# Input-projection weight loads moved ahead into the normalisation stage, a rebased semaphore count in the mixer finish stage, and small tidying of layout constants and block counts

A Trainium2 kernel in raw Bass, reviewed for correctness before it was run.

## The reference

~~~python
import math
import jax
import jax.numpy as jnp
from jax import lax
import numpy as np
D_MODEL = 1024
BATCH = 1
SEQ = 1024
DEPTH = 2
GRID_W = 64
CTX_LEN = 256
N_GROUPS = 4
GROUP_W = D_MODEL // N_GROUPS
MIX_W = N_GROUPS * GROUP_W
N_H = 4
HEAD_DIM = GROUP_W // N_H
ROT_DIM = HEAD_DIM // 2
ROPE_THETA = 10000.0
Q_BLOCK = 128
DIFF_QK = HEAD_DIM // 2
MLA_Q_RANK = D_MODEL // 4
MLA_KV_RANK = D_MODEL // 8
MLA_NOPE = HEAD_DIM
MLA_ROPE = ROT_DIM
GLA_DK = HEAD_DIM // 2
GLA_GATE_RANK = 16
GLA_GATE_NORM = 16.0
RET_DK = HEAD_DIM // 2
CHUNK = 64
FFN_HIDDEN = -(-8 * D_MODEL // (3 * 256)) * 256
RMS_EPS = 1e-6
IN_SIZES = (
    N_H * 2 * DIFF_QK, N_H * 2 * DIFF_QK, N_H * HEAD_DIM,
    MLA_Q_RANK, MLA_KV_RANK, MLA_ROPE,
    N_H * GLA_DK, N_H * GLA_DK, N_H * HEAD_DIM, N_H * HEAD_DIM,
    GLA_GATE_RANK, GLA_GATE_RANK,
    N_H * RET_DK, N_H * RET_DK, N_H * HEAD_DIM, N_H * HEAD_DIM,
)
IN_WIDTH = sum(IN_SIZES)
IN_SPLITS = tuple(int(s) for s in np.cumsum(IN_SIZES)[:-1])
kernel_name = 'hybrid_parallel_group_dit_trunk'
def rms_norm(x, g):
    xf = x.astype(jnp.float32)
    y = xf * lax.rsqrt(jnp.mean(xf * xf, axis=-1, keepdims=True) + RMS_EPS)
    return (y * g.astype(jnp.float32)).astype(x.dtype)
def modulate(h, shift, scale):
    return h * (1.0 + scale) + shift
def axial_rope(rows, rot_dim):
    row = jnp.repeat(jnp.arange(rows, dtype=jnp.float32), GRID_W)
    col = jnp.tile(jnp.arange(GRID_W, dtype=jnp.float32), rows)
    n_freq = rot_dim // 4
    freqs = ROPE_THETA ** (-jnp.arange(n_freq, dtype=jnp.float32) / n_freq)
    ang = jnp.concatenate([row[:, None] * freqs, col[:, None] * freqs], axis=-1)
    return jnp.cos(ang), jnp.sin(ang)
def apply_rope(t, cos, sin):
    t1, t2 = jnp.split(t, 2, axis=-1)
    c, s = cos[:, None, :], sin[:, None, :]
    return jnp.concatenate([t1 * c - t2 * s, t1 * s + t2 * c], axis=-1).astype(t.dtype)
def attend(q, k, v, map_w):
    s = jnp.einsum('bqhmd,bkhmd->bhmqk', q, k).astype(jnp.float32)
    p = jax.nn.softmax(s, axis=-1)
    w = jnp.einsum('bhmqk,mh->bhqk', p, map_w.astype(jnp.float32))
    return jnp.einsum('bhqk,bkhd->bqhd', w.astype(v.dtype), v)
def blocked_attend(q, k, v, map_w):
    B, Lq = q.shape[:2]
    qb = q.reshape((B, Lq // Q_BLOCK, Q_BLOCK) + q.shape[2:]).swapaxes(0, 1)
    ob = lax.map(lambda qi: attend(qi, k, v, map_w), qb)
    return ob.swapaxes(0, 1).reshape((B, Lq) + ob.shape[3:])
def _chunks(t):
    B, L, H, d = t.shape
    return t.reshape(B, L // CHUNK, CHUNK, H, d).transpose(1, 0, 3, 2, 4)
def _unchunk(t):
    n, B, H, C, d = t.shape
    return t.transpose(1, 0, 3, 2, 4).reshape(B, n * C, H, d)
def gla_chunk_scan(q, k, v, log_a, state0):
    causal = jnp.tril(jnp.ones((CHUNK, CHUNK), dtype=bool))[:, :, None]
    def step(S, blk):
        qc, kc, vc, ac = blk
        b = jnp.cumsum(ac, axis=2)
        rel = jnp.where(causal, b[:, :, :, None, :] - b[:, :, None, :, :], -jnp.inf)
        scores = jnp.einsum('bhid,bhjd,bhijd->bhij', qc, kc, jnp.exp(rel))
        b_end = b[:, :, -1:, :]
        o = (jnp.einsum('bhij,bhje->bhie', scores, vc)
             + jnp.einsum('bhid,bhde->bhie', qc * jnp.exp(b), S))
        S_new = (jnp.exp(b_end)[:, :, 0, :, None] * S
                 + jnp.einsum('bhjd,bhje->bhde', kc * jnp.exp(b_end - b), vc))
        return S_new, o
    S_fin, out = lax.scan(step, state0, (_chunks(q), _chunks(k), _chunks(v), _chunks(log_a)))
    return _unchunk(out).astype(v.dtype), S_fin
def retention_chunk_scan(q, k, v, log_gamma, state0):
    pos = jnp.arange(CHUNK, dtype=jnp.float32)
    rel = pos[:, None] - pos[None, :]
    decay_in = jnp.exp(jnp.where(rel >= 0, rel * log_gamma[:, None, None], -jnp.inf))
    decay_q = jnp.exp((pos[None, :] + 1.0) * log_gamma[:, None])[None, :, :, None]
    decay_k = jnp.exp((CHUNK - 1.0 - pos[None, :]) * log_gamma[:, None])[None, :, :, None]
    decay_chunk = jnp.exp(CHUNK * log_gamma)[None, :, None, None]
    def step(S, blk):
        qc, kc, vc = blk
        inner = jnp.einsum('bhid,bhjd->bhij', qc, kc) * decay_in
        o = (jnp.einsum('bhij,bhje->bhie', inner, vc)
             + jnp.einsum('bhid,bhde->bhie', qc, S) * decay_q)
        S_new = decay_chunk * S + jnp.einsum('bhjd,bhje->bhde', kc * decay_k, vc)
        return S_new, o
    S_fin, out = lax.scan(step, state0, (_chunks(q), _chunks(k), _chunks(v)))
    return _unchunk(out).astype(v.dtype), S_fin
def bidirectional_scan(scan, ctx_in, lat_in, with_ctx):
    def rev(t):
        return jnp.flip(t, 1) if t.ndim == 4 else t
    qc, kc, vc, dcf, dcb = ctx_in
    ql, kl, vl, dlf, dlb = lat_in
    s0 = jnp.zeros((qc.shape[0], qc.shape[2], qc.shape[3], vc.shape[3]), jnp.float32)
    oc_f, sc_f = scan(qc, kc, vc, dcf, s0)
    oc_b, sc_b = scan(rev(qc), rev(kc), rev(vc), rev(dcb), s0)
    ol_f, _ = scan(ql, kl, vl, dlf, sc_f)
    ol_b, _ = scan(rev(ql), rev(kl), rev(vl), rev(dlb), sc_b)
    o_ctx = (oc_f + rev(oc_b)) if with_ctx else None
    return o_ctx, ol_f + rev(ol_b)
def diff_attention(p_ctx, p_lat, rope, lam_vecs, sub_g, lambda_init, with_ctx):
    def prep(q, k, v, rotate):
        B, L = q.shape[:2]
        q = q.reshape(B, L, 2 * N_H, DIFF_QK)
        k = k.reshape(B, L, 2 * N_H, DIFF_QK)
        if rotate:
            q, k = apply_rope(q, *rope), apply_rope(k, *rope)
        return (q.reshape(B, L, N_H, 2, DIFF_QK) * DIFF_QK ** -0.5,
                k.reshape(B, L, N_H, 2, DIFF_QK),
                v.reshape(B, L, N_H, HEAD_DIM))
    lq1, lk1, lq2, lk2 = lam_vecs.astype(jnp.float32)
    lam = jnp.exp(jnp.sum(lq1 * lk1)) - jnp.exp(jnp.sum(lq2 * lk2)) + lambda_init
    map_w = jnp.stack([jnp.ones((N_H,), jnp.float32), jnp.broadcast_to(-lam, (N_H,))])
    def finish(o):
        return (rms_norm(o, sub_g) * (1.0 - lambda_init)).reshape(o.shape[0], o.shape[1], GROUP_W)
    qc, kc, vc = prep(*p_ctx, False)
    ql, kl, vl = prep(*p_lat, True)
    o_lat = blocked_attend(ql, jnp.concatenate([kc, kl], 1), jnp.concatenate([vc, vl], 1), map_w)
    o_ctx = finish(attend(qc, kc, vc, map_w)) if with_ctx else None
    return o_ctx, finish(o_lat)
def latent_attention(p_ctx, p_lat, rope, q_g, kv_g, w_uq, w_ukv, with_ctx):
    scale = (MLA_NOPE + MLA_ROPE) ** -0.5
    def prep(q_c, kv_c, k_r, rotate):
        B, L = q_c.shape[:2]
        q = (rms_norm(q_c, q_g) @ w_uq).reshape(B, L, N_H, MLA_NOPE + MLA_ROPE)
        kv = (rms_norm(kv_c, kv_g) @ w_ukv).reshape(B, L, N_H, MLA_NOPE + HEAD_DIM)
        q_nope, q_rope = q[..., :MLA_NOPE], q[..., MLA_NOPE:]
        k_nope, v = kv[..., :MLA_NOPE], kv[..., MLA_NOPE:]
        k_rope = k_r[:, :, None, :]
        if rotate:
            q_rope, k_rope = apply_rope(q_rope, *rope), apply_rope(k_rope, *rope)
        k_rope = jnp.broadcast_to(k_rope, (B, L, N_H, MLA_ROPE))
        q = jnp.concatenate([q_nope, q_rope], -1)[:, :, :, None, :] * scale
        k = jnp.concatenate([k_nope, k_rope], -1)[:, :, :, None, :]
        return q, k, v
    map_w = jnp.ones((1, N_H), jnp.float32)
    qc, kc, vc = prep(*p_ctx, False)
    ql, kl, vl = prep(*p_lat, True)
    o_lat = blocked_attend(ql, jnp.concatenate([kc, kl], 1), jnp.concatenate([vc, vl], 1), map_w)
    def flat(o):
        return o.reshape(o.shape[0], o.shape[1], GROUP_W)
    o_ctx = flat(attend(qc, kc, vc, map_w)) if with_ctx else None
    return o_ctx, flat(o_lat)
def gated_linear_attention(p_ctx, p_lat, w_gate, b_gate, out_g, with_ctx):
    def prep(q, k, v, r, g_f, g_b):
        B, L = q.shape[:2]
        gates = [jax.nn.log_sigmoid((g @ w_gate[d] + b_gate[d]).astype(jnp.float32))
                 .reshape(B, L, N_H, GLA_DK) / GLA_GATE_NORM for d, g in enumerate((g_f, g_b))]
        return (q.reshape(B, L, N_H, GLA_DK) * GLA_DK ** -0.5, k.reshape(B, L, N_H, GLA_DK),
                v.reshape(B, L, N_H, HEAD_DIM), gates[0], gates[1]), r
    def finish(o, r):
        B, L = o.shape[:2]
        return (rms_norm(o, out_g) * jax.nn.silu(r).reshape(B, L, N_H, HEAD_DIM)).reshape(B, L, GROUP_W)
    ctx_in, r_c = prep(*p_ctx)
    lat_in, r_l = prep(*p_lat)
    o_ctx, o_lat = bidirectional_scan(gla_chunk_scan, ctx_in, lat_in, with_ctx)
    return (finish(o_ctx, r_c) if with_ctx else None), finish(o_lat, r_l)
def retention(p_ctx, p_lat, rope, decay_logits, out_g, with_ctx):
    log_gamma = jax.nn.log_sigmoid(decay_logits.astype(jnp.float32))
    def prep(q, k, v, g, rotate):
        B, L = q.shape[:2]
        q = q.reshape(B, L, N_H, RET_DK)
        k = k.reshape(B, L, N_H, RET_DK) * RET_DK ** -0.5
        if rotate:
            q, k = apply_rope(q, *rope), apply_rope(k, *rope)
        return (q, k, v.reshape(B, L, N_H, HEAD_DIM), log_gamma[0], log_gamma[1]), g
    def finish(o, g):
        B, L = o.shape[:2]
        return (rms_norm(o, out_g) * jax.nn.silu(g).reshape(B, L, N_H, HEAD_DIM)).reshape(B, L, GROUP_W)
    ctx_in, g_c = prep(*p_ctx, False)
    lat_in, g_l = prep(*p_lat, True)
    o_ctx, o_lat = bidirectional_scan(retention_chunk_scan, ctx_in, lat_in, with_ctx)
    return (finish(o_ctx, g_c) if with_ctx else None), finish(o_lat, g_l)
def hybrid_mixer(hc, hl, rope, lambda_init, with_ctx, w_in, diff_lam, diff_norm,
                 mla_q_norm, mla_kv_norm, mla_w_uq, mla_w_ukv,
                 gla_w_gate, gla_b_gate, gla_norm, ret_decay, ret_norm, w_out):
    pc = jnp.split(hc @ w_in, IN_SPLITS, axis=-1)
    pl = jnp.split(hl @ w_in, IN_SPLITS, axis=-1)
    dc, dl = diff_attention(pc[0:3], pl[0:3], rope, diff_lam, diff_norm, lambda_init, with_ctx)
    mc, ml = latent_attention(pc[3:6], pl[3:6], rope, mla_q_norm, mla_kv_norm, mla_w_uq, mla_w_ukv, with_ctx)
    gc, gl = gated_linear_attention(pc[6:12], pl[6:12], gla_w_gate, gla_b_gate, gla_norm, with_ctx)
    rc, rl = retention(pc[12:16], pl[12:16], rope, ret_decay, ret_norm, with_ctx)
    out_l = jnp.concatenate([dl, ml, gl, rl], axis=-1) @ w_out
    out_c = (jnp.concatenate([dc, mc, gc, rc], axis=-1) @ w_out) if with_ctx else None
    return out_c, out_l
def swiglu(h, w_in, w_out):
    gate, up = jnp.split(h @ w_in, 2, axis=-1)
    return (jax.nn.silu(gate) * up) @ w_out
def setup_inputs(seed: int = 0) -> dict:
    key = jax.random.key(seed)
    ks = jax.random.split(key, 22)
    def nrm(k, shape, s):
        return jax.random.normal(k, shape, jnp.float32) * s
    eps = 2.0 ** (-5.0 - np.arange(N_H))
    ret_logit = jnp.asarray(np.log((1.0 - eps) / eps).astype(np.float32))
    return {
        'x': nrm(ks[0], (BATCH, SEQ, D_MODEL), 1.0),
        'c': nrm(ks[1], (BATCH, D_MODEL), 1.0),
        'ctx': nrm(ks[2], (BATCH, CTX_LEN, D_MODEL), 1.0),
        'c_ctx': nrm(ks[3], (D_MODEL,), 1.0),
        'ada_w': nrm(ks[4], (DEPTH, D_MODEL, 6 * D_MODEL), 0.5 * D_MODEL ** -0.5),
        'ada_b': nrm(ks[5], (DEPTH, 6 * D_MODEL), 0.02),
        'norm_g': 1.0 + nrm(ks[6], (DEPTH, 4, D_MODEL), 0.02),
        'w_in': nrm(ks[7], (DEPTH, D_MODEL, IN_WIDTH), D_MODEL ** -0.5),
        'diff_lam': nrm(ks[8], (DEPTH, 4, DIFF_QK), 0.1),
        'diff_norm': 1.0 + nrm(ks[9], (DEPTH, HEAD_DIM), 0.02),
        'mla_q_norm': 1.0 + nrm(ks[10], (DEPTH, MLA_Q_RANK), 0.02),
        'mla_kv_norm': 1.0 + nrm(ks[11], (DEPTH, MLA_KV_RANK), 0.02),
        'mla_w_uq': nrm(ks[12], (DEPTH, MLA_Q_RANK, N_H * (MLA_NOPE + MLA_ROPE)), MLA_Q_RANK ** -0.5),
        'mla_w_ukv': nrm(ks[13], (DEPTH, MLA_KV_RANK, N_H * (MLA_NOPE + HEAD_DIM)), MLA_KV_RANK ** -0.5),
        'gla_w_gate': nrm(ks[14], (DEPTH, 2, GLA_GATE_RANK, N_H * GLA_DK), GLA_GATE_RANK ** -0.5),
        'gla_b_gate': nrm(ks[15], (DEPTH, 2, N_H * GLA_DK), 0.1),
        'gla_norm': 1.0 + nrm(ks[16], (DEPTH, HEAD_DIM), 0.02),
        'ret_decay': ret_logit + nrm(ks[17], (DEPTH, 2, N_H), 0.01),
        'ret_norm': 1.0 + nrm(ks[18], (DEPTH, HEAD_DIM), 0.02),
        'w_out': nrm(ks[19], (DEPTH, MIX_W, D_MODEL), MIX_W ** -0.5),
        'ffn_w_in': nrm(ks[20], (DEPTH, D_MODEL, 2 * FFN_HIDDEN), D_MODEL ** -0.5),
        'ffn_w_out': nrm(ks[21], (DEPTH, FFN_HIDDEN, D_MODEL), FFN_HIDDEN ** -0.5),
    }
def reference(x, c, ctx, c_ctx, ada_w, ada_b, norm_g, w_in, diff_lam, diff_norm,
              mla_q_norm, mla_kv_norm, mla_w_uq, mla_w_ukv, gla_w_gate, gla_b_gate,
              gla_norm, ret_decay, ret_norm, w_out, ffn_w_in, ffn_w_out):
    rows = x.shape[1] // GRID_W
    rope = axial_rope(rows, ROT_DIM)
    s_lat = jax.nn.silu(c)
    s_ctx = jax.nn.silu(c_ctx)
    xl, xc = x, ctx
    for l in range(DEPTH):
        with_ctx = l < DEPTH - 1
        lambda_init = 0.8 - 0.6 * math.exp(-0.3 * l)
        mod_l = jnp.split((s_lat @ ada_w[l] + ada_b[l])[:, None, :], 6, axis=-1)
        mod_c = jnp.split(s_ctx @ ada_w[l] + ada_b[l], 6, axis=-1)
        g = norm_g[l]
        hl = modulate(rms_norm(xl, g[0]), mod_l[0], mod_l[1])
        hc = modulate(rms_norm(xc, g[0]), mod_c[0], mod_c[1])
        mc, ml = hybrid_mixer(hc, hl, rope, lambda_init, with_ctx, w_in[l], diff_lam[l], diff_norm[l],
                              mla_q_norm[l], mla_kv_norm[l], mla_w_uq[l], mla_w_ukv[l],
                              gla_w_gate[l], gla_b_gate[l], gla_norm[l], ret_decay[l], ret_norm[l], w_out[l])
        xl = xl + mod_l[2] * rms_norm(ml, g[1])
        hl = modulate(rms_norm(xl, g[2]), mod_l[3], mod_l[4])
        xl = xl + mod_l[5] * rms_norm(swiglu(hl, ffn_w_in[l], ffn_w_out[l]), g[3])
        if with_ctx:
            xc = xc + mod_c[2] * rms_norm(mc, g[1])
            hc = modulate(rms_norm(xc, g[2]), mod_c[3], mod_c[4])
            xc = xc + mod_c[5] * rms_norm(swiglu(hc, ffn_w_in[l], ffn_w_out[l]), g[3])
    return xl
_drawn_inputs = setup_inputs
def setup_inputs(seed=0):
    import zlib
    import numpy as np
    out = dict(_drawn_inputs(seed))
    spreads = {}
    factors = {'diff_lam': 5.914,
     'diff_norm': 8.0,
     'mla_q_norm': 8.0,
     'mla_kv_norm': 8.0,
     'gla_b_gate': 5.286,
     'gla_norm': 8.0,
     'ret_norm': 8.0}
    for name, (base, spread) in spreads.items():
        noise = np.random.default_rng([zlib.crc32(name.encode()), seed]).standard_normal(out[name].shape)
        drawn = base * np.exp(spread * noise) if base else spread * noise
        out[name] = jnp.asarray(drawn.astype(out[name].dtype))
    for name, factor in factors.items():
        out[name] = (out[name] * factor).astype(out[name].dtype)
    return out
~~~

## The kernel before

This version passed the check below.

Parts that the change does not touch are left out, as marked.

~~~python
from contextlib import ExitStack
import concourse.bass as bass
from concourse import mybir
F32 = mybir.dt.float32
F32R = mybir.dt.float32r
ALU = mybir.AluOpType
ACT = mybir.ActivationFunctionType
AX = mybir.AxisListType
P = 128
BANK = 512
D = 1024
KD = D // P
CTX, LAT = 256, 1024
N = CTX + LAT
NT = N // P
CT = CTX // P
DEPTH = 2
NH = 4
HD = 64
DK = 32
QR, KVR = 256, 128
MQ = HD + DK
GR = 16
CH = 64
NC = N // CH
CC = CTX // CH
HID = 2816
KH = HID // P
EPS = 1e-6
GATE_NORM = 16.0
LIMIT = 80.0
SIZES = (("dq", 256), ("dk", 256), ("dv", 256), ("mq", QR), ("mkv", KVR), ("mr", DK), ("gq", 128), ("gk", 128),
         ("gv", 256), ("gr", 256), ("gf", GR), ("gb", GR), ("rq", 128), ("rk", 128), ("rv", 256), ("rg", 256))
COL = {}
IN_W = 0
# ... lines 36 to 38 left out
IN_CHUNKS = 8
IN_C = IN_W // IN_CHUNKS
ADA_FIRST = 2 * KD
ADA_M = BANK // P
ADA_T = 2
MAPS = 3 * NH
OUTS = 2 * NH
R_H = 0
R_A = KD * N
R_QKD = R_A
R_GR = R_QKD + 4 * N
R_QM = R_GR + 4 * N
R_KM = R_QM + 4 * N
R_VM = R_KM + 4 * N
R_VD = R_VM + NT * 256
R_GZ = R_VD + NT * 256
R_B = R_GZ + 2 * N
H_LO, H_HI = R_H, R_A
ARENA = 50048
MIX_LO, MIX_HI = R_H, ARENA - KD * N
FFN_T = BANK
ACT_HI = R_A + KD * N
ACT_LO = ACT_HI + KH * FFN_T
W_AT = ACT_LO + KH * FFN_T
UNIT = KH // 2 * P
def lambda_init(layer):
    import math
    return 0.8 - 0.6 * math.exp(-0.3 * layer)
def build(nc, t):
    ctx = ExitStack()
    with ctx:
        def sb(name, shape):
            return ctx.enter_context(nc.sbuf_tensor(name, shape, F32))
        made = {}
        def sem(name):
            if name not in made:
                made[name] = ctx.enter_context(nc.semaphore(name))
            return made[name]
        proj = nc.dram_tensor("proj", [N, IN_W], F32).ap()
        att = nc.dram_tensor("att", [N, 512], F32).ap()
        scans = nc.dram_tensor("scans", [2, N, 512], F32).ap()
        xdram = nc.dram_tensor("xdram", [P, KD, N], F32).ap()
        sb("arena", [P, ARENA])
        arena_at = nc.sbuf_base - 4 * ARENA
        placed = {}
        def region(start, *dims, parts=P, dtype=F32):
            size = 1
            for d in dims:
                size *= d
            assert start + size <= ARENA
            key = (start, size, dtype is F32R)
            if key not in placed:
                name = f"{'part' if dtype is F32R else 'region'}_{start}_{size}"
                placed[key] = nc.alloc_sbuf_tensor_at(name, [P, size], dtype, offset=arena_at + 4 * start)
            a = placed[key][0:parts, :]
            if len(dims) == 2:
                a = a.rearrange("p (a b) -> p a b", a=dims[0])
            if len(dims) == 3:
                a = a.rearrange("p (a b c) -> p a b c", a=dims[0], b=dims[1])
            if len(dims) == 4:
                a = a.rearrange("p (a b c d) -> p a b c d", a=dims[0], b=dims[1], c=dims[2])
            return a
        def region_r(start, *dims):
            return region(start, *dims, dtype=F32R)
        psum = ctx.enter_context(nc.psum_tensor("psum", [P, 8 * BANK], F32))
# ... lines 104 to 142 left out
        def handover(who, eng):
            turn[who] += 1
            eng.drain().then_inc(sem("stage_done"), 1)
            eng.wait_ge(sem("stage_done"), 5 * turn[who])
        def first_token(layer, last_part):
            return CTX if last_part and layer == DEPTH - 1 else 0
        def spans(c0):
            return [(c, min(BANK, N - c)) for c in range(c0, N, BANK)]
        def streams(c0):
            return ([(1, 0, CTX)] if c0 == 0 else []) + [(0, CTX, N)]
        Y1 = R_A + KD * N
        X_AT = R_A + 2 * KD * N
        NORMS = [dict(y=None, pre=0, layer=0, c0=0)]
        for _l in range(DEPTH):
            NORMS.append(dict(y=Y1, gate=2, gain=1, pre=3, layer=_l, c0=first_token(_l, True)))
            NORMS.append(dict(y=R_H, gate=5, gain=3, pre=0 if _l < DEPTH - 1 else None, layer=_l,
                              c0=first_token(_l, True)))
        for _n in NORMS:
            _n["pre_layer"] = _n["layer"] + (_n.get("gate") == 5)
        sq_count, read_count, rs_count = [], [], []
        _a = _b = _c = 0
        for _n in NORMS:
            sq_count.append(_a)
            read_count.append(_b)
            rs_count.append(_c)
            _a += KD * (_n["pre"] is not None)
            _b += KD * (_n["pre"] is not None) + (_n["y"] is not None)
            _c += (_n["y"] is not None) + (_n["pre"] is not None)
        SQ_SUM, SQ_NEW = H_HI, H_HI + N
        N_SQ, N_TMP, N_RS = X_AT + KD * N, X_AT + (KD + 2) * N, X_AT + (KD + 4) * N
        WIN_LO, WIN_HI, WIN_OUT = Y1, Y1 + 2 * KD * IN_C, Y1 + 4 * KD * IN_C
        assert WIN_OUT + NT * IN_C <= R_B
        def blocks(l):
            b = [(a, n) for a, n in spans(first_token(l, True))]
            before = len(spans(0)) if l else 0
            return [(before + j, a, n) for j, (a, n) in enumerate(b)]
        def back(l, block=None):
            j = 0 if block is None else block[0] - (len(spans(0)) if l else 0) + 1
            done = (l * len(spans(0)) + l + j)
            mixers = l + (j > 0)
            units = KD * (2 * done - mixers)
            if block is None:
                c0 = first_token(l, True)
                return 1, KD, (MIX_HI, MIX_LO), Y1, R_A + 2 * N, units, KD * done, c0, N - c0
            return 2, KH // 2, (ACT_HI, ACT_LO), R_H, W_AT, units, KD * done, block[1], block[2]
        def unit_slots(w_at, block, size):
            second = w_at + 5 * size if block is None else H_HI + 2 * N if block[1] + block[2] == N else w_at
            return [w_at, second], [w_at + (1 + i) * size for i in range(2)], [w_at + (3 + i) * size for i in range(2)]
        assert W_AT + 5 * UNIT <= ARENA
        assert R_A + 2 * N + 6 * KD * P <= Y1
        WF = [[W_AT + (3 * half + i) * KD * P for i in range(3)] for half in range(2)]
        SILU_AT = W_AT + 6 * KD * P
        assert SILU_AT + FFN_T <= ARENA
        SCANS = ((0, CC), (CC, NC))
        def in_turn(x, d, a, b):
# ... lines 198 to 208 left out
        T_IN = [region(R_H + s * IN_W, IN_W) for s in range(2)]
        T_RD, T_RM, T_RR = take(16, DK), [take(1, DK) for _ in range(2)], take(8, DK)
        T_S = [(take(n, DK), take(n, DK)) for n in (16, 1, 8, NH)]
        T_QN = [take(3, P) for _ in range(2)]
        T_QNT, T_GT = take(3, P), take(P, parts=2 * GR)
        T_G = [region(lam_at + 6 * DK + s * (2 * P + 2 * GR), 2 * P + 2 * GR) for s in range(2)]
        T_MQ, T_MK = take(NH, MQ), take(NH, MQ)
        def in_steps(eng, count, parts):
# ... lines 217 to 222 left out
            for t in range(peeled):
                step(t, t % 2, t)
            with eng.Fori(peeled // 2, count // 2) as u:
                for s in range(2):
                    step(2 * u + s, s, None)
            for t in range(count, count + lag):
                step(t, t % 2, t)
        T_SS = sb("ss", [P, 2])
        T_RS = sb("rs", [P, 2])
        assert _at[0] <= R_A
        E = [region(R_H + d * 4 * N, NC, 4, CH) for d in range(2)]
        KS, KDE, QD, QS = range(4)
        R_O = R_B
        RESET = region(R_B, N)
        R_T = R_B + NC * 256
        T1, T2, T3 = (region(R_T + i * N, N) for i in range(3))
        _at[0] = R_T
        R_V = R_T
        _at[0] += 4 * 256
        V = [[region(R_V + (2 * d + p) * 256, NH * HD, parts=CH) for p in range(2)] for d in range(2)]
        EST = [[take(3, CH) for p in range(2)] for d in range(2)]
        QBD = [[take(NH, CH) for p in range(2)] for d in range(2)]
        SCM = [take(NH, CH, parts=CH) for d in range(2)]
        UM = [take(NH, HD) for d in range(2)]
        STATE = [take(NH * HD) for d in range(2)]
        KDT = [take(P, parts=CH) for d in range(2)]
        _at[0] = R_H
        A_QM = take(NH, P, parts=MQ)
        A_P = [take(N) for _ in range(4)]
        A_PT = [take(NT, P) for _ in range(2)]
        A_CM, A_NM, A_L, A_LS = take(3), take(MAPS), take(MAPS, 2), take(MAPS)
        A_RL, A_SC, A_NL = take(OUTS), take(NH), take(NH)
        STACK = 3 * DK
        K_STACK = [region_r(at, NH, N)[0:STACK] for at in (R_GR, R_GZ)]
        A_OUT = region(R_GZ + NH * N, NT, OUTS * HD)
        Q_AT = R_GZ + NH * N + NT * OUTS * HD
        Q_STACK = region_r(Q_AT, 2, NH, P)[0:STACK]
        Q_HI = Q_AT + 2 * NH * P
        assert Q_HI + 2 * N <= ARENA
        K_HI, K_LO = R_H, R_H + 2 * N
        assert _at[0] <= R_A
        TURNED = 3 * BANK
        def score_pieces(nk):
            return [(c, w, 1, c > 0) for c, w in spans(0)] if nk == NT else [(0, CTX, 3, True)]
        def exp_parts(nk):
            return (0, BANK, N) if nk == NT else (0, P, CTX)
        JOIN_AT = {6: 4, 8: 5, 10: 6}
        VALUES_AT = {3: 0, 4: 1, 5: 2, 6: 3, 8: 4, 10: 5}
        TURN_AT = {2: 0, 3: 1, 4: 2, 5: 3, 7: 4, 9: 5, 11: 6}
        LATE_JOIN_AT = {0: 7}
        LATE_VALUES_AT = {0: 6, 2: 7}
        LATE_TURN_AT = {1: 7}
        def att_tiles(eng, count, step):
# ... lines 276 to 278 left out
            def tile(i, first):
                for m in range(MAPS):
                    own = [(i, now[m]) if m in now else None for now, _ in tables]
                    step(m, i, *own if first else [b or a for a, b in zip(own, late(m, i))])
            tile(0, True)
            with eng.Fori(1, count) as i:
                tile(i, False)
            for m in range(3):
# ... lines 287 to 290 left out
        F_HM = [take(D) for _ in range(2)]
        F_SB = [take(512) for _ in range(2)]
        F_G = [take(512) for _ in range(2)]
        F_SG = [take(512) for _ in range(2)]
        F_SQ, F_OUTG = take(D), take(D)
        F_SS, F_RS = take(16), [take(16) for _ in range(2)]
        ADA_ROWS0 = region(R_B, ADA_FIRST * P, parts=2)
        F_ADA = [take(ADA_T, KD, BANK) for _ in range(2)]
        F_ROWS = take(ADA_T * BANK, parts=2)
        def fin_loop(l):
            return (0, NT, 0) if l == 0 else (CT, NT - CT, NT // 2)
        FREE = {
            "pe": dict(rows_made=2, rows_turned=1, in_made1=10, turned1=2, made2=1, turned3=1, o_made0=2, o_made1=2,
                       u_made0=1, u_made1=1, turned=4, pv_made=2, fin_turned=2, yb_made=2, gate_made=1,
                       up_made=1),
            "act": dict(rows_kept=1, in_kept0=2, qn_ready=2, kept12=1, mk_ready=1, kept7=1, kd_kept0=1, kd_kept1=1, o_kept0=1,
                        o_kept1=1, exp_done=1, head_done=1, pt_act=1, fin_kept_a=2, fin_rs=1, yb_kept=2,
                        silu_done=1, proj_out=16),
            "dve": dict(ada_kept=1, in_kept1=2, roped=2, kept0=1, mq_ready=1, kept6=1, scm_ready0=1,
                        scm_ready1=1, pt_dve=1, att_kept=2, fin_kept_v=2, fin_ss=1, wb_ready=2, sq_added=1,
                        wf_ready0=1, wf_ready1=1, up_done=1, fin_ready=1),
        }
        def free(who, eng):
            for name, n in FREE[who].items():
                eng.sem_inc(sem(name), n)
        block = ctx.enter_context(nc.Block())
        @block.sync
        def _(sp):
            for dst, name in ((ident, "c_ident"), (rope, "c_rope"), (heads, "c_heads"), (causal, "c_causal"),
                              (rel, "c_rel"), (steps, "c_steps"), (sil_in, "cond")):
                sp.dma_start(dst[:], t[name]).then_inc(sem("const_in"), 16)
            for dst, name in ((gains, "norm_g"), (ada_b, "ada_b")):
                sp.dma_start(dst[:], t[name]).then_inc(sem("const_in"), 16)
            def first_modulation():
                for c in range(ADA_FIRST // ADA_M):
                    sp.dma_start(region(R_H + c * ADA_M * D, ADA_M * D), t["ada_w"][c]).then_inc(sem(f"ada0_in{c}"), 16)
                handover("sp", sp)
            def small(l):
                for dst, src in ((wuq, t["w_uq"][l]), (wukv, t["w_ukv"][l]), (bgate[:], t["b_gate"][l]),
                                 (qnorm[:], t["q_norm"][l]), (kvnorm[:], t["kv_norm"][l]),
                                 (dec_in[:, 8:10], t["decay_col"][l]), (lam_v, t["lam"][l].partition_broadcast(P)),
                                 (dec_in[:, 0:8], t["decay"][l].partition_broadcast(P))):
                    sp.dma_start(dst, src).then_inc(sem("small_in"), 16)
                sp.wait_ge(sem("wgate_zero"), l + 1)
                for d in range(2):
                    sp.dma_start(wgate[d * GR:(d + 1) * GR, d, :], t["w_gate"][l, :, d, :]).then_inc(sem("small_in"), 16)
            def norm(i):
                n = NORMS[i]
                c0 = n["c0"]
                src = t["x"] if i <= 1 else xdram
                for k in range(KD):
                    sp.dma_start(region(X_AT, KD, N)[:, k, c0:N], src[:, k, c0:N]).then_inc(sem(f"x_in{k}"), 16)
                if n["y"] is not None:
                    last = n["pre"] is None
                    for k in range(KD):
                        sp.wait_ge(sem("x_new"), (i - 1) * KD + k + 1)
                        xk = region(X_AT, KD, N)[:, k, c0:N]
                        dst = t["out"][:, k, :] if last else xdram[:, k, c0:N]
                        sp.dma_start(dst, xk).then_inc(sem("x_out"), 16)
                    sp.wait_ge(sem("x_out"), 16 * KD * i)
                handover("sp", sp)
            def project(l):
                small(l)
                with sp.Fori(0, IN_CHUNKS // 2) as u:
                    for s in range(2):
                        sp.wait_ge(sem("in_made1"), l * 40 + u * 10 + 5 * (s + 1))
                        sp.dma_start(region(WIN_LO + s * KD * IN_C, KD * IN_C),
                                     t["w_in"][l, 2 * u + s]).then_inc(sem(f"win_in{s}"), 16)
                handover("sp", sp)
            def prepare(l):
                sp.dma_start(region(R_VD, NT, 256), proj.rearrange("(t p) c -> p t c", p=P)[:, :, COL["dv"]:COL["dv"] + 256]
                             ).then_inc(sem("vd_in"), 16)
                with sp.Fori(0, NT // 2) as u:
                    for s in range(2):
                        for read in ("roped", "qn_ready"):
                            sp.wait_ge(sem(read), l * NT + 2 * u + s + 1)
                        row = proj.rearrange("(t p) c -> p t c", p=P)[:, 2 * u + s, :]
                        sp.dma_start(region(R_H + s * IN_W, IN_W), row).then_inc(sem(f"tile_in{s}"), 16)
                        sp.wait_ge(sem("turned1"), l * NT + 2 * u + s + 1)
                        sp.dma_start(T_G[s][:, 0:2 * P], row[:, COL["gq"]:COL["gq"] + 2 * P]).then_inc(sem(f"g_in{s}"), 16)
                        sp.dma_start(T_G[s][:, 2 * P:], row[:, COL["gf"]:COL["gf"] + 2 * GR]).then_inc(sem(f"g_in{s}"), 16)
                sp.wait_ge(sem("vd_in"), 16 * (l + 1))
                handover("sp", sp)
            def scan(l, g):
                inst = 2 * l + g
                col = COL["rv" if g else "gv"]
                for a, b in SCANS:
                    with sp.Fori(0, (b - a) // 2) as pair:
                        i = a + 2 * pair
                        for p in range(2):
# ... lines 381 to 391 left out
            def attend(l):
                for first, count, base, nk in att_loops(l):
                    with sp.Fori(0, count) as i:
                        sp.wait_ge(sem("att_kept"), (base + i) * OUTS + OUTS + 2)
                        sp.dma_start(att.rearrange("(t p) c -> p t c", p=P)[:, first + i, :], A_OUT[:, first + i, :]
# ... lines 397 to 399 left out
            def finish(l):
                c0, count, base = fin_loop(l)
                sp.dma_start(F_OUTG, t["out_g"][l].partition_broadcast(P)).then_inc(sem("outg_in"), 16)
                with sp.Fori(0, count // 2) as u:
                    for s in range(2):
                        sp.wait_ge(sem("fin_turned"), 2 * base + 2 * u + s + 1)
# ... lines 406 to 414 left out
            def project_back(l, block=None):
# ... lines 416 to 418 left out
                alone = int(raw[0] == raw[1])
                with sp.Fori(0, KD // 2) as u:
                    for s in range(2):
                        for j in range(per):
# ... lines 423 to 427 left out
            def hidden(l, block):
                with sp.Fori(0, KH) as u:
                    for half in range(2):
                        sp.wait_ge(sem(f"wf_ready{half}"), block[0] * KH + u + 1)
# ... lines 432 to 452 left out
        def _(pe):
# ... lines 454 to 494 left out
            def project(l):
                h = [region_r(at, KD, N) for at in (H_HI, H_LO)]
                with pe.Fori(0, IN_CHUNKS // 2) as u:
                    for s in range(2):
                        w = [region_r(at + s * KD * IN_C, KD, IN_C) for at in (WIN_HI, WIN_LO)]
                        pe.wait_ge(sem("win_ready"), l * IN_CHUNKS + 2 * u + s + 1)
                        for tt in range(NT):
                            n, par = 5 * s + tt // 2, tt % 2
# ... lines 503 to 508 left out
            def prepare(l):
                pe.wait_ge(sem("small_in"), 160 * (l + 1))
                def turn_first(t, s):
                    T = l * NT + t
# ... lines 513 to 528 left out
                def multiply(t, s):
                    T = l * NT + t
# ... lines 531 to 539 left out
                def turn_last(t, s):
                    T = l * NT + t
# ... lines 542 to 551 left out
            def scan(l, g):
                inst = 2 * l + g
                for a, b in SCANS:
                    with pe.Fori(0, (b - a) // 2) as pair:
                        i = a + 2 * pair
                        for p in range(2):
                            n = inst * NC + i + p
                            for d in range(2):
                                pe.wait_ge(sem(f"est_ready{d}"), n + 1)
                                pe.wait_ge(sem(f"scm_ready{d}"), n + 1)
                                mm(bank(d, NH * CH, CH), EST[d][p][:, KS, :], QBD[d][p].rearrange("p h i -> p (h i)"),
                                   start=True, stop=True).then_inc(sem(f"sc_made{d}"), 1)
                                pe.wait_ge(sem(f"kd_kept{d}"), n + 1)
                                nc.tensor.transpose(bank(2 + d, P), EST[d][p][:, KDE:QD + 1, :].rearrange("p a b -> p (a b)"), ident[:]
                                                    ).then_inc(sem(f"kd_turned{d}"), 1)
                            for d in range(2):
                                pe.wait_ge(sem(f"state_ready{d}"), n + inst + 1)
                                pe.wait_ge(sem(f"o_kept{d}"), n + 1)
                                mm(bank(4 + d, NH * HD, CH), EST[d][p][:, QD, :], STATE[d], start=True, stop=False,
                                   skip_group_check=True)
                            for d in range(2):
                                pe.wait_ge(sem(f"v_in{d}{p}"), 16 * (inst * (NC // 2) + a // 2 + pair + 1))
                                pe.wait_ge(sem(f"kd_kept{d}"), n + 2)
                                pe.wait_ge(sem(f"scm_ready{d}"), n + 2)
                                mm(bank(6 + d, NH * HD), KDT[d], V[d][p], start=True, stop=True
                                   ).then_inc(sem(f"u_made{d}"), 1)
                            for d in range(2):
                                for h in range(NH):
                                    last = mm(bank(4 + d, NH * HD, CH)[:, h * HD:(h + 1) * HD], SCM[d][:, h, :],
                                              V[d][p][:, h * HD:(h + 1) * HD], start=False, stop=(h == NH - 1),
                                              skip_group_check=True)
                                last.then_inc(sem(f"o_made{d}"), 1)
                handover("pe", pe)
            def attend(l):
                for first, count, base, nk in att_loops(l):
                    def scores(m, i):
# ... lines 588 to 595 left out
                        else:
                            c, j = (m - NH) // NH, m % NH
                            q, k = Q_STACK[:, c, j, :], K_STACK[c][:, j, :]
                        waits = True
                        for c, w, n, tail in score_pieces(nk):
                            if tail and waits:
                                pe.wait_ge(sem("exp_done"), M0 + m + 1)
                                waits = False
                            mm(psum[:, c:c + w], q, k[:, c:c + w], start=True, stop=True).then_inc(sem("scored"), n)
                    def turn_probs(i, o):
                        T = base + i
# ... lines 607 to 632 left out
                            values(*of_values)
                        if of_turn:
                            turn_probs(*of_turn)
                    att_tiles(pe, count, step)
                handover("pe", pe)
            def finish(l):
                c0, count, base = fin_loop(l)
                def modulate(t, s):
                    pe.wait_ge(sem(f"ada_in{s}"), 8 * ADA_T * (t - s) + 16 * ADA_T)
                    pe.wait_ge(sem("rows_kept"), t + 1)
                    for j in range(ADA_T):
                        last = modulation_rows(4 + j, F_ADA[s][:, j])
                    last.then_inc(sem("rows_made"), 1)
                def turn_tile(t, s):
                    T = 2 * base + t
                    pe.wait_ge(sem("fin_ready"), T + 2)
                    if l == 0:
                        pe.wait_ge(sem("rows_kept"), t + 2)
                        pe.wait_ge(sem("ada_kept"), t + 1)
                    pe.wait_ge(sem("fin_kept_a"), T + 1)
                    pe.wait_ge(sem("fin_kept_v"), T + 1)
                    for k in range(KD):
                        last = nc.tensor.transpose(bank(2 * s + k // 4)[:, (k % 4) * P:(k % 4 + 1) * P],
                                                   F_HM[s][:, k * P:(k + 1) * P], ident[:])
                    last.then_inc(sem("fin_turned"), 1)
                    if l == 0:
                        modulation_turn(6, F_ROWS, ADA_T * ADA_M).then_inc(sem("rows_turned"), 1)
                in_steps(pe, count, [(1, turn_tile)] + ([(0, modulate)] if l == 0 else []))
                handover("pe", pe)
            def project_back(l, block=None):
                per, kk, src_at, _, w_at, units, chunks, t0, n = back(l, block)
                src = [region_r(at, KD if per == 1 else KH, N if per == 1 else FFN_T) for at in src_at]
                pieces = spans(t0) if per == 1 else [(0, n)]
                first = t0 if per == 1 else 0
                _, hi, lo = unit_slots(w_at, block, kk * P)
                with pe.Fori(0, KD // 2) as u:
                    for s in range(2):
                        for j in range(per):
# ... lines 671 to 682 left out
            def hidden(l, block):
                index, t0, n = block
                h = [region_r(at, KD, N) for at in (H_HI, H_LO)]
                with pe.Fori(0, KH) as u:
                    for half in range(2):
                        w = [region_r(at, KD, P) for at in WF[half][1:]]
                        pe.wait_ge(sem(f"wf_ready{half}"), index * KH + u + 2)
                        pe.wait_ge(sem("up_done" if half else "silu_done"), index * KH + u + 1)
                        for k in range(KD):
                            last = mm3(bank(half, n), [x[:, k, :] for x in w], [x[:, k, t0:t0 + n] for x in h],
# ... lines 693 to 713 left out
        def _(act):
# ... lines 715 to 725 left out
            def norm(i):
                n = NORMS[i]
                c0 = n["c0"]
                reads = read_count[i]
                passes = [p for p in ("y", "pre") if n[p] is not None]
                for pas, which in enumerate(passes):
                    if which == "y":
                        reads += 1
# ... lines 734 to 748 left out
                    activation(r[:, c0:N], r[:, c0:N], ACT.Exp, scale=-0.5).then_inc(sem("rstd_ready"), 1)
                if n["pre"] is not None:
                    for k in range(KD):
                        act.wait_ge(sem("h_normed"), KD * i + k + 1)
# ... lines 753 to 758 left out
            def project(l):
                def part(c, s):
                    act.wait_ge(sem(f"win_in{s}"), 16 * (l * (IN_CHUNKS // 2) + c + 1))
                    nc.scalar.copy(region_r(WIN_HI + s * KD * IN_C, KD * IN_C), region(WIN_LO + s * KD * IN_C, KD * IN_C)
                                   ).then_inc(sem("win_hi"), 1)
                def chunk(u, s, is_last):
                    for j in range(5):
# ... lines 766 to 769 left out
                        if j == 0:
                            act.wait_ge(sem("proj_out"), 16 * (l * IN_CHUNKS + 2 * u + s + 1))
                        nc.scalar.copy(region(WIN_OUT, NT, IN_C)[:, 2 * j, :], bank(n % 2, IN_C)
                                       ).then_inc(sem("in_kept0"), 1)
                    for par in range(2):
                        act.wait_ge(sem(f"in_kept{par}"), l * 40 + u * 10 + 5 * (s + 1) + 2)
                    act.dma_start(proj.rearrange("(t p) (c w) -> p t c w", p=P, w=IN_C)[:, :, 2 * u + s, :],
                                  region(WIN_OUT, NT, IN_C)).then_inc(sem("proj_out"), 16)
                part(0, 0)
                with act.Fori(0, IN_CHUNKS // 2 - 1) as u:
                    for s in range(2):
                        chunk(u, s, False)
                for s in range(2):
                    chunk(IN_CHUNKS // 2 - 1, s, s == 1)
                act.wait_ge(sem("proj_out"), 16 * (IN_CHUNKS * (l + 1) + 1))
                handover("act", act)
            def prepare(l):
# ... lines 787 to 792 left out
                def norm_ranks(t, s):
                    T = l * NT + t
# ... lines 795 to 808 left out
                def keep_first(t, s):
                    T = l * NT + t
# ... lines 811 to 818 left out
                def keep_products(t, s):
                    T = l * NT + t
# ... lines 821 to 867 left out
            def scan(l, g):
                inst = 2 * l + g
                for a, b in SCANS:
                    with act.Fori(0, (b - a) // 2) as pair:
                        i = a + 2 * pair
                        for p in range(2):
# ... lines 874 to 892 left out
            def attend(l):
                for first, count, base, nk in att_loops(l):
                    def step(m, i, of_join, of_values, of_turn):
                        if i is not None:
                            T = base + i
                            act.wait_ge(sem("max_ready"), MAPS * T + m + 1)
                            act.wait_ge(sem("turned"), OUTS * T + (m // 2 + 3 if m < 4 else m + 1 if m < 8 else m // 2 + 5))
                            for j, name in enumerate(("head_done", "exp_done")):
                                a, b = exp_parts(nk)[j:j + 2]
                                activation(A_P[m % 4][:, a:b], psum[:, a:b], ACT.Exp, bias=A_NM[:, m:m + 1],
                                           accum_out=A_L[:, m, j:j + 1]).then_inc(sem(name), 1)
                        if of_turn:
                            n, o = OUTS * (base + of_turn[0]) + of_turn[1], of_turn[1]
                            act.wait_ge(sem("turned"), n + 5)
                            act.wait_ge(sem("pv_made"), n + 1)
                            w = 4 if nk == NT else 1
                            nc.scalar.copy(A_PT[o % 2][:, 0:w, :].rearrange("p a b -> p (a b)"),
                                           psum[:, TURNED:TURNED + w * P]).then_inc(sem("pt_act"), 1)
                    att_tiles(act, count, step)
                handover("act", act)
            def finish(l):
                c0, count, base = fin_loop(l)
                def square(t, s):
                    T = 2 * base + t
                    act.wait_ge(sem("fin_sum"), T + 1)
                    act.wait_ge(sem("fin_ss"), T + 1)
                    activation(F_SQ, F_HM[s], ACT.Square).then_inc(sem("fin_sq"), 1)
                    act.wait_ge(sem("fin_ready"), T)
                    activation(F_SG[s], F_G[s], ACT.Silu)
                def rstd(t, s):
                    T = 2 * base + t
                    act.wait_ge(sem("fin_ss"), T + 2)
                    activation(F_RS[s], F_SS, ACT.Ln, scale=1.0 / HD, bias=eps[:, 0:1])
                    act.drain()
                    activation(F_RS[s], F_RS[s], ACT.Exp, scale=-0.5).then_inc(sem("fin_rs"), 1)
                def keep_rows(t, s):
                    act.wait_ge(sem("rows_made"), t + 3)
                    act.wait_ge(sem("rows_turned"), t + 1)
                    nc.scalar.copy(F_ROWS, psum[0:2, 4 * BANK:(4 + ADA_T) * BANK]).then_inc(sem("rows_kept"), 1)
                def keep(t, s):
                    act.wait_ge(sem("fin_turned"), 2 * base + t + 3)
                    for b in range(2):
                        last = nc.scalar.copy(region_r(MIX_HI, KD, NT, P)[:, 4 * b:4 * b + 4, c0 + t, :],
# ... lines 936 to 939 left out
            def project_back(l, block=None):
# ... lines 941 to 959 left out
                for s in range(2):
                    chunk(s, s, s == 0)
                with act.Fori(1, KD // 2) as u:
                    for s in range(2):
                        chunk(2 * u + s, s, False)
                keep(KD - 1, 1)
                handover("act", act)
            def hidden(l, block):
# ... lines 968 to 973 left out
                def gate(u):
                    act.wait_ge(sem("gate_made"), index * KH + u + 2)
                    act.wait_ge(sem("up_done"), index * KH + u + 1)
                    activation(region(SILU_AT, n), bank(0, n), ACT.Silu).then_inc(sem("silu_done"), 1)
                def product_part(u):
                    act.wait_ge(sem("up_done"), index * KH + u + 2)
                    nc.scalar.copy(region_r(ACT_HI, KH, FFN_T)[:, u, 0:n], region(ACT_LO, KH, FFN_T)[:, u, 0:n]
                                   ).then_inc(sem("act_hi"), 1)
                part(0, 0)
                part(0, 1)
                activation(silu_warm[:], eps[:], ACT.Silu)
                with act.Fori(1, KH) as u:
                    part(u, 0)
                    gate(u - 1)
# ... lines 988 to 1010 left out
        def _(dve):
# ... lines 1012 to 1073 left out
            def project(l):
                v.memset(wgate, 0.0).then_inc(sem("wgate_zero"), 1)
                def part(c, s):
                    dve.wait_ge(sem("win_hi"), l * IN_CHUNKS + c + 1)
                    lo = WIN_LO + s * KD * IN_C
                    rest(region_r(lo, KD * IN_C), region(lo, KD * IN_C), region_r(WIN_HI + s * KD * IN_C, KD * IN_C)
                         ).then_inc(sem("win_ready"), 1)
                def chunk(u, s, is_last):
                    for j in range(5):
# ... lines 1083 to 1085 left out
                        if j == 0:
                            dve.wait_ge(sem("proj_out"), 16 * (l * IN_CHUNKS + 2 * u + s + 1))
                        dve.wait_ge(sem("in_made1"), l * 40 + u * 10 + n + 11)
                        v.tensor_copy(region(WIN_OUT, NT, IN_C)[:, 2 * j + 1, :], bank(2 + n % 2, IN_C)
# ... lines 1090 to 1106 left out
            def prepare(l):
# ... lines 1108 to 1119 left out
                def rotate_tile(t, s):
                    T = l * NT + t
# ... lines 1122 to 1128 left out
                def keep_diff(t, s):
                    T = l * NT + t
# ... lines 1131 to 1135 left out
                def keep_queries(t, s):
                    T = l * NT + t
# ... lines 1138 to 1286 left out
            def finish(l):
# ... lines 1288 to 1295 left out
                def sum_squares(t, s):
                    T = 2 * base + t
# ... lines 1298 to 1301 left out
                def scale(t, s):
                    T = 2 * base + t
# ... lines 1304 to 1311 left out
                    dve.drain()
                    v.tensor_tensor(hm[:, 512:1024], hm[:, 512:1024], F_SG[s], ALU.mult).then_inc(sem("fin_ready"), 1)
                def keep(t, s):
                    dve.wait_ge(sem("fin_kept_a"), 2 * base + t + 3)
# ... lines 1316 to 1356 left out
            def hidden(l, block):
# ... lines 1358 to 1363 left out
                def product(u):
                    dve.wait_ge(sem("up_made"), index * KH + u + 2)
                    dve.wait_ge(sem("silu_done"), index * KH + u + 2)
                    x = region(ACT_LO, KH, FFN_T)[:, u, 0:n]
                    v.tensor_tensor(x, region(SILU_AT, n), bank(1, n), ALU.mult).then_inc(sem("up_done"), 1)
                    dve.wait_ge(sem("act_hi"), index * KH + u + 1)
                    rest(region_r(ACT_LO, KH, FFN_T)[:, u, 0:n], x, region_r(ACT_HI, KH, FFN_T)[:, u, 0:n])
# ... lines 1371 to 1396 left out
        def _(pool):
# ... lines 1398 to 1420 left out
            def attend(l):
                for first, count, base, nk in att_loops(l):
                    def tile(i, is_first):
                        before = MAPS * (base + i)
                        if not is_first:
                            pool.wait_ge(sem("scored"), 3 * (before - 2 * NH))
                        elif before:
                            pool.wait_ge(sem("scored"), 3 * before)
                        nc.gpsimd.tensor_copy(A_QM, region(R_QM, 4, NT, P, parts=MQ)[:, :, first + i, :]
                                              ).then_inc(sem("qm_staged"), 1)
                        pool.drain()
                        if not is_first:
                            pool.wait_ge(sem("scored"), 3 * before)
                        for part, at in enumerate((Q_HI, Q_HI, R_QKD)):
                            for j in range(NH):
# ... lines 1436 to 1467 left out
def constants():
# ... lines 1469 to 1476 left out
    cos[CTX:] = np.tile(np.cos(ang), (1, 2))
    sin[CTX:] = np.tile(np.sin(ang), (1, 2))
# ... lines 1479 to 1491 left out
def laid_out(i):
# ... lines 1493 to 1523 left out
    r["out_g"] = np.concatenate([np.tile(a["diff_norm"], (1, NH)), one, np.tile(a["gla_norm"], (1, NH)),
                                 np.tile(a["ret_norm"], (1, NH))], 1)
    return r
def kernel(**inputs):
# ... lines 1528 to 1532 left out
    t = {n: nc.dram_tensor("in_" + n, a.shape, mybir.dt.from_np(a.dtype), kind="ExternalInput").ap() for n, a in arrays.items()}
    t["out"] = nc.dram_tensor("out_latent", (P, KD, LAT), F32, kind="ExternalOutput").ap()
# ... lines 1535 to 1539 left out
~~~

## The change

The first pair of `w_in` chunks for a layer is now fetched by the sync engine during the normalisation stage that precedes the projection, so that the projection need not start by waiting for DMA. A helper `load_win` serves both places, and the loop in `project` begins at pair 1. The `fin_ready` semaphore gets two initial credits instead of one, with its waits raised by one to match, so it follows the same convention as the other double-buffered semaphores. The `ARENA` line, `blocks` and the `done` count are rewritten without changing their values.

~~~diff
--- before.py
+++ after.py
@@ -52,10 +52,10 @@
 R_VM = R_KM + 4 * N
 R_VD = R_VM + NT * 256
 R_GZ = R_VD + NT * 256
 R_B = R_GZ + 2 * N
+ARENA = 50048
 H_LO, H_HI = R_H, R_A
-ARENA = 50048
 MIX_LO, MIX_HI = R_H, ARENA - KD * N
 FFN_T = BANK
 ACT_HI = R_A + KD * N
 ACT_LO = ACT_HI + KH * FFN_T
@@ -172,14 +172,13 @@
         N_SQ, N_TMP, N_RS = X_AT + KD * N, X_AT + (KD + 2) * N, X_AT + (KD + 4) * N
         WIN_LO, WIN_HI, WIN_OUT = Y1, Y1 + 2 * KD * IN_C, Y1 + 4 * KD * IN_C
         assert WIN_OUT + NT * IN_C <= R_B
         def blocks(l):
-            b = [(a, n) for a, n in spans(first_token(l, True))]
             before = len(spans(0)) if l else 0
-            return [(before + j, a, n) for j, (a, n) in enumerate(b)]
+            return [(before + j, a, n) for j, (a, n) in enumerate(spans(first_token(l, True)))]
         def back(l, block=None):
             j = 0 if block is None else block[0] - (len(spans(0)) if l else 0) + 1
-            done = (l * len(spans(0)) + l + j)
+            done = l * (len(spans(0)) + 1) + j
             mixers = l + (j > 0)
             units = KD * (2 * done - mixers)
             if block is None:
                 c0 = first_token(l, True)
@@ -307,9 +306,9 @@
                         o_kept1=1, exp_done=1, head_done=1, pt_act=1, fin_kept_a=2, fin_rs=1, yb_kept=2,
                         silu_done=1, proj_out=16),
             "dve": dict(ada_kept=1, in_kept1=2, roped=2, kept0=1, mq_ready=1, kept6=1, scm_ready0=1,
                         scm_ready1=1, pt_dve=1, att_kept=2, fin_kept_v=2, fin_ss=1, wb_ready=2, sq_added=1,
-                        wf_ready0=1, wf_ready1=1, up_done=1, fin_ready=1),
+                        wf_ready0=1, wf_ready1=1, up_done=1, fin_ready=2),
         }
         def free(who, eng):
             for name, n in FREE[who].items():
                 eng.sem_inc(sem(name), n)
@@ -333,14 +332,20 @@
                     sp.dma_start(dst, src).then_inc(sem("small_in"), 16)
                 sp.wait_ge(sem("wgate_zero"), l + 1)
                 for d in range(2):
                     sp.dma_start(wgate[d * GR:(d + 1) * GR, d, :], t["w_gate"][l, :, d, :]).then_inc(sem("small_in"), 16)
+            def load_win(l, u, s):
+                sp.dma_start(region(WIN_LO + s * KD * IN_C, KD * IN_C), t["w_in"][l, 2 * u + s]
+                             ).then_inc(sem(f"win_in{s}"), 16)
             def norm(i):
                 n = NORMS[i]
                 c0 = n["c0"]
                 src = t["x"] if i <= 1 else xdram
                 for k in range(KD):
                     sp.dma_start(region(X_AT, KD, N)[:, k, c0:N], src[:, k, c0:N]).then_inc(sem(f"x_in{k}"), 16)
+                if n["pre"] == 0:
+                    for s in range(2):
+                        load_win(n["pre_layer"], 0, s)
                 if n["y"] is not None:
                     last = n["pre"] is None
                     for k in range(KD):
                         sp.wait_ge(sem("x_new"), (i - 1) * KD + k + 1)
@@ -350,13 +355,12 @@
                     sp.wait_ge(sem("x_out"), 16 * KD * i)
                 handover("sp", sp)
             def project(l):
                 small(l)
-                with sp.Fori(0, IN_CHUNKS // 2) as u:
+                with sp.Fori(1, IN_CHUNKS // 2) as u:
                     for s in range(2):
                         sp.wait_ge(sem("in_made1"), l * 40 + u * 10 + 5 * (s + 1))
-                        sp.dma_start(region(WIN_LO + s * KD * IN_C, KD * IN_C),
-                                     t["w_in"][l, 2 * u + s]).then_inc(sem(f"win_in{s}"), 16)
+                        load_win(l, u, s)
                 handover("sp", sp)
             def prepare(l):
                 sp.dma_start(region(R_VD, NT, 256), proj.rearrange("(t p) c -> p t c", p=P)[:, :, COL["dv"]:COL["dv"] + 256]
                              ).then_inc(sem("vd_in"), 16)
@@ -644,9 +648,9 @@
                         last = modulation_rows(4 + j, F_ADA[s][:, j])
                     last.then_inc(sem("rows_made"), 1)
                 def turn_tile(t, s):
                     T = 2 * base + t
-                    pe.wait_ge(sem("fin_ready"), T + 2)
+                    pe.wait_ge(sem("fin_ready"), T + 3)
                     if l == 0:
                         pe.wait_ge(sem("rows_kept"), t + 2)
                         pe.wait_ge(sem("ada_kept"), t + 1)
                     pe.wait_ge(sem("fin_kept_a"), T + 1)
@@ -916,9 +920,9 @@
                     T = 2 * base + t
                     act.wait_ge(sem("fin_sum"), T + 1)
                     act.wait_ge(sem("fin_ss"), T + 1)
                     activation(F_SQ, F_HM[s], ACT.Square).then_inc(sem("fin_sq"), 1)
-                    act.wait_ge(sem("fin_ready"), T)
+                    act.wait_ge(sem("fin_ready"), T + 1)
                     activation(F_SG[s], F_G[s], ACT.Silu)
                 def rstd(t, s):
                     T = 2 * base + t
                     act.wait_ge(sem("fin_ss"), T + 2)
~~~

## The check

The check is the build for the chip, then a run in the instruction-level simulator with its race detector on. The run must end, and the outputs must be finite and agree with the reference within bounds. The ways it can end:

A. it passes
B. a data race: two accesses to the same memory (SBUF, PSUM or DRAM) that nothing orders, a PSUM bank conflict among them
C. a semaphore race: a wait that different increments can meet, or an increment or clear that is not ordered with a wait and can change what the wait sees
D. deadlock or hang: instructions wait on each other for ever, whether the build finds the cycle, the simulator stops, or the run times out
E. NaN or inf turns up in an output or on the way
F. wrong values: finite, but they differ from the reference by more than the check allows
G. a read of memory that was never written or still holds another tile's data, or an access out of bounds
H. the build refuses the kernel: no space, an operand or instruction that the hardware rules do not allow, or a check of the builder such as low-precision accumulation
I. the chip stops the program with an error

## The review, before the run

**Early load, destination.** With N = 1280 and KD = 8, R_A is 10240, Y1 is 20480 and X_AT is 30720. IN_W sums to 2752, so IN_C is 344.

`load_win` writes at WIN_LO = Y1 and covers 20480..25984. The normalisation buffers whose addresses are visible lie elsewhere:
- x occupies 30720..40960, and N_SQ, N_TMP and N_RS lie above that.
- H_LO and H_HI occupy 0..20480, and SQ_SUM and SQ_NEW lie inside H_HI.

WIN_HI (25984..31488) does overlap x, but only ACT writes it, in `project`, after the handover.

**Does a loading norm use Y1?** `if n["pre"] == 0` holds for NORMS[0], whose y is None, and NORMS[2], whose y is R_H. Norms with y=Y1 have `pre=3`, and the last has None. Norm bodies on ACT and DVE are partly left out, so a hidden scratch use of Y1 cannot be fully excluded. The visible scratch addresses do not suggest one.

**Earlier owners of those bytes.**
- Before norm 0, the first modulation fills only 0..16384, plus rows at R_B = 38400.
- Before norm 2, the last FFN block has PE reading ACT_HI at 20480..31744.
- The x loads at the head of the same norm overwrite ACT_HI's tail and ACT_LO, so they already need the stage handover. The new DMAs are issued after them on the same engine, so they are covered too.
- The alternate raw weight slot at H_HI + 2N ends at 14208, below Y1.

**In flight across the handover.** SP's `drain` does not prove that the weight DMA landed. The first consumer is ACT `part(c, s)`, which waits `16 * (l * (IN_CHUNKS // 2) + c + 1)` on `win_in{s}`. DVE follows through `win_hi`, and PE through `win_ready`.

**`win_in` counts.** Each slot gets one load in the norm and three from `sp.Fori(1, IN_CHUNKS // 2)`. That is 64 per layer, as before. For layer 1 the prefetch takes the semaphore from 64 to 80, after ACT has waited for 64. Within a layer, two loads of one slot never overlap, because the next waits on `in_made1`.

**Dropped pair-0 wait.** It asked for l*40+5 and l*40+10. `in_made1` starts at 10 and gains 40 per layer, so at project entry it was already met. For pair 1, slot 0, the wait is l*40+15, meaning chunk 0's five odd tiles are multiplied. That is unchanged.

**Layer index.** `pre_layer` is 0 for NORMS[0] and 0 + True = 1 for NORMS[2], so the right layer's weights are fetched. Integer indexing `t["w_in"][l, s]` has the same shape as the looped form.

**`fin_ready`.**
- PE needs scale of tile T finished. Before, T+2 less 1 credit gave T+1 increments; now T+3 less 2 gives T+1.
- ACT needs tile T-2 scaled before it rewrites `F_SG[s]`. Before, T less 1 gave T-1; now T+1 less 2 gives T-1.
- Layer 1 starts at T = 10 with 2+10 = 12. ACT waits 11 and passes; PE waits 13, which is the first new scale.
- At T = 0 and 1, ACT's waits of 1 and 2 are met by DVE's initial credits. `fin_turned` works the same way.
- The credits and later increments all come from DVE in program order, so no mixed-producer semaphore race appears.
- A third waiter in elided code would be weakened by one. SP reloads tiles on `fin_turned`, and the visible stages need no other waiter.

**Tidying.** `ARENA` is still defined before MIX_HI uses it. `l * (len(spans(0)) + 1) + j` equals the old sum, and `blocks` returns the same tuples.

**Numerics and build.** Arithmetic and operand forms are unchanged. `Fori` with a start of 1 is already used elsewhere (`pe`/`act` loops), and the region names reuse the same key.

**Least trusted place.** The Y1 range during norms 0 and 2 deserves the least trust: hidden norm code touching 20480..25984 would race with the prefetch. Next is an unseen `fin_ready` waiter.

Chances: A 0.89, B 0.05, C 0.015, D 0.015, E 0.005, F 0.01, G 0.005, H 0.008, I 0.002.

Forecast: A

## The result

The version passed the check.

## Which parts matter

Each of these was run through the same check:

- the change without its part at lines 354 to 358 (from `with sp.Fori(0, IN_CHUNKS // 2) as u:`) of the kernel before: failed with a data race ("RaceCondition: Single-core race (core 0) / WRITE(region_20480_2752_168) without proper synchronization with prior op WRITE(part_20480_2752_1667) which is DVE instruction #39, but this WRITE is only synchronized with DVE instructions through #38. The current op is SDMA packets on HWDGE queue of SP (qSPDynamicHW) engines 0,1,2,3,4,5,6,7,8,9,10,11,12,13,14,15 (#33 on engine 0). / Prior Instruction I-10620 : DVE TensorTensor wait:S[win_hi]>=1 out=[dt.float32r@part_20480_2752_1667_set:[[2752, 128], [1, 2752]]] in=[dt.float32@region_20480_2752_168_set:[[2752, ")
- the change without its part at lines 648 to 920 (from `pe.wait_ge(sem("fin_ready"), T + 2)`) of the kernel before: failed with a data race ("RaceCondition: Single-core race (core 0) / READ(region_10240_1024_120) without proper synchronization with prior op WRITE(region_10240_1024_120) which is DVE instruction #1505, but this READ is only synchronized with DVE instructions through #1502. / Prior Instruction I-12300 : DVE TensorTensor out=[dt.float32@region_10240_1024_120_set:[[1024, 128], [1, 256]]] in=[dt.float32@region_10240_1024_120_set:[[1024, 128], [1, 256]], dt.float32@region_16384_1024_129_set:[[1024, 128], [1, 256]]] op=AluOpType.mult ")

## Why

The version passed. Two runs with a part left out show which counts the change depends on.

**The projection loop must start at pair 1.** `load_win(n["pre_layer"], 0, s)` already loads pair 0 in the normalisation stage. The run that kept `sp.Fori(0, IN_CHUNKS // 2)` loaded it again and raced. The tool named a DMA write of `region_20480_2752` against the DVE TensorTensor write of `part_20480_2752` that waits on `win_hi` at 1. WIN_LO is 20480 and KD*IN_C is 8 × 344 = 2752, so this is slot 0. The DVE instruction is the in-place `rest(region_r(lo, KD * IN_C), ...)` of `part`.

The wait in that loop gave no protection. At layer 0, trip 0, slot 0 it asks for `in_made1` at 5, and PE credits 10 at the start. With the start at 1, the first wait is 15, which needs five real increments. Those come from PE matmuls that follow `win_ready`, after DVE has finished with slot 0.

**`win_in` counts balance.** Each slot gets one early load and three in the loop, 64 per layer. ACT's wait `16 * (l * (IN_CHUNKS // 2) + c + 1)` therefore needs no change. Within a layer the next load of a slot waits on `in_made1`, and PE reaches that only after ACT has seen the previous load land. Layer 1's early load does not wait on `in_made1`; it follows the handover that ends layer 0's projection. Two loads of one slot are never in flight on one semaphore.

**Where the early load lands.** Slots 0 and 1 occupy 20480..25984. Among the norms, only those with `pre == 0` load them, which are NORMS[0] (no `y`) and NORMS[2] (`y=R_H`). The norms with `y=Y1` have `pre=3`. A guard such as `n["pre"] is not None` would have written weights over `y` at Y1 (not run).

Before NORMS[2], PE used ACT_HI at 20480..31744. The five-engine `stage_done` handover separates that stage from the load. The x loads at the head of the same norm, which cover 30720..40960, already rely on it. Data still in flight when SP drains is covered by ACT's `win_in` wait.

**`fin_ready` moves credit and waits together.** With two credits, PE's `T + 3` needs T+1 real increments, so tile T has been scaled. ACT's `T + 1` needs T−1, so the previous user of `F_SG[s]` is done. Both equal the old requirement. Layer 1 starts at T = 10 with the count at 12, and the same arithmetic holds.

The run with the old waits and the new credit raced on a read of `region_10240_1024`. The prior write was a DVE multiply of that region by `region_16384_1024`. If `take` starts at 10240, its order puts `F_HM[0]` at 10240 and `F_OUTG` at 16384, so the write is the gain multiply in `scale`. The printed text does not name the reading engine. PE's transpose fits, because `T + 2` less two credits lets it read tile T after only T tiles are scaled.

The opposite slip, raised waits with one credit, would leave PE's last wait of layer 0 at 12 against a total of 1 + 10 = 11, and PE would hang (not run).

**The rest keeps its values.** `l * (len(spans(0)) + 1) + j` equals the old sum, `blocks` returns the same tuples, and `ARENA` is still defined before `MIX_LO`.

The evidence does not show that the early load saves time. It does not separate the PE wait from the ACT wait, which were left out together. The norm bodies are partly left out of the text, so their freedom from Y1 rests on the pass.

## On a chip

Nothing shown ran on a chip, so the time gained by the early load is open; it shares the 16 DMA engines with the x loads and stores of the same stage (the Trainium skill, "DMA: Bandwidth & Descriptors"). The same page warns that two DMAs in flight on one semaphore can meet a wait early, and by the code this does not arise for `win_in`, since each slot has its own semaphore and one load in flight.

## The review in hindsight

The forecast was right. Two steps decided it. One was the `fin_ready` subtraction, "now T+3 less 2 gives T+1" for PE and "now T+1 less 2 gives T-1" for ACT. The other was the `win_in` count of one early load and three in the loop.

The runs with a part left out bear on the same two places. The review also saw that the dropped pair-0 wait "was already met", which is why a repeated pair-0 load races instead of waiting.

It named Y1 during norms 0 and 2 as least trusted. The address and guard work it gave there was sound, and the remaining doubt lay in lines left out. There is no real flaw to name.

## What to carry to other kernels

When a load moves to an earlier stage, remove it from the old loop and recount its semaphore; a wait already met by initial credits will not hold back a duplicate load, as the first run with a part left out shows. When a semaphore's initial credit changes, subtract the credit from every wait on it and compare the number of real increments required before and after. One credit too many for an unchanged wait can let a reader in before the last write; the second such run raced in this way.
